# Two-layer hybrid attention and convolution network with routed expert layers

A Trainium2 kernel in raw Bass, and a series of changes to it. Each change is traced through the code, then its result is given.

The kernel runs two layers, each with an attention and convolution part followed by sixteen routed experts that work in blocks of 64 slots, and every engine has its own program tied to the others by semaphores and, except for the sync engine, phase barriers. The sync engine streams weight units through a ring of six slots, counted by `ring_full` and `ring_free`. In the expert loop the Pool engine gathers token rows into `xg`, the tensor engine transposes them into PSUM bank `B_XT`, a copy brings them to `xT`, and the two hidden products go to `B_W13`. The activation engine makes `sg`, the vector engine makes `gg`, and the second product in `B_W2` is copied one block later to `ym`, from which Pool scatters rows into `yD[l]` by the indices in `sidx`. The counts `xt_full`, `xt_rdy`, `y_rdy` and `scat` rise block by block, and the first two scatters carry only `NO_ROW` indices because the output side runs behind the gather.

## The inputs

The reference program's inputs, by name, type and shape:

~~~text
x: float32 [1, 256, 1024]
c: float32 [1, 1024]
ctx: float32 [1, 256, 1024]
c_ctx: float32 [1024]
w_ada: float32 [2, 1024, 6144]
b_ada: float32 [2, 6144]
g_mix: float32 [2, 1024]
w_in: float32 [2, 1024, 2560]
diff_lambda: float32 [2, 4, 64]
diff_norm_g: float32 [2, 128]
attn_sink: float32 [2, 4]
conv_w: float32 [2, 31, 256]
conv_b: float32 [2, 256]
conv_ln_g: float32 [2, 256]
conv_ln_b: float32 [2, 256]
w_out: float32 [2, 1024, 1024]
g_ffn: float32 [2, 1024]
router_w: float32 [1024, 16]
router_bias: float32 [16]
w1: float32 [2, 16, 1024, 512]
w3: float32 [2, 16, 1024, 512]
w2: float32 [2, 16, 512, 1024]
g_final: float32 [1024]
~~~

## The kernel

This version passes the check below. Parts that the changes do not touch are left out, as marked.

~~~python
import math
from contextlib import ExitStack
import concourse.bass as bass
import numpy as np
from concourse import mybir
P = 128
D = 1024
KD = D // P
S_LAT = 256
S_CTX = 256
TOK = S_LAT + S_CTX
TILES = TOK // P
DEPTH = 2
GRID_W = 64
HD = 64
BLK_A, BLK_B = 4, 2
BLK = BLK_A + BLK_B
VW = 512 + 128
CH = 256
KCONV = 31
PADC = KCONV // 2
E_N, E_G, E_F = 16, 4, 512
SLOT = 64
JMAX = TOK // SLOT
EPS = 1e-6
BIG = 1e30
NO_ROW = 1 << 20
WINDOW = 128
CHUNK = 512
ADA_N = 6 * D // CHUNK
IN_N = 5
OUT_N = D // CHUNK
UNITS = ADA_N + IN_N + OUT_N + 3 * E_N
RING = 6
C_ID, C_TRI, C_ONE = 0, 128, 256
C_ROPE = 384
C_MASK = C_ROPE + 2 * 128
C_I16 = C_MASK + 2 * 256
C_I4 = C_I16 + 16
C_TOK = C_I4 + 4
C_W = C_TOK + TILES
def routed(l):
    return TOK if l < DEPTH - 1 else S_LAT
def lambda_init(l):
    return 0.8 - 0.6 * math.exp(-0.3 * l)
# ... lines 46 to 68 left out
    def put(key, banks=range(8), bank=None):
        if bank is None:
            name = tuple(banks)
            bank = name[turn.get(name, 0) % len(name)]
            turn[name] = turn.get(name, 0) + 1
        plan[key] = (bank, uses[bank])
        uses[bank] += 1
# ... lines 76 to 118 left out
def in_jobs(l):
    q_tiles = TILES if l == 0 else 2
    return ([("uc", f) for f in (2, 3, 0, 1)] + [("ka", t) for t in range(TILES)] + [("b", t) for t in range(TILES)]
            + [("va", t) for t in range(TILES)] + [("qa", t) for t in range(q_tiles)])
def units_of(l):
    return [(i, u) for i in range(TILES if l == 0 else 2) for u in range(BLK)]
def t_jobs(l):
    return [(n, m) for n, (_, u) in enumerate(units_of(l)) for m in range(1 if u < BLK_A else 2)]
# ... lines 127 to 139 left out
def hybrid_moe_kernel(nc, A):
    fp32, i32 = mybir.dt.float32, mybir.dt.int32
    ALU, ACT, AX = mybir.AluOpType, mybir.ActivationFunctionType, mybir.AxisListType
    PLAN, USES = bank_plan()
    ctx = ExitStack()
    with ctx:
        def sb(name, shape, dt=fp32):
            return ctx.enter_context(nc.sbuf_tensor(name, shape, dt))
        def sem(name):
            return ctx.enter_context(nc.semaphore(name))
        def sems(name, n):
            return [sem(f"{name}_{k}") for k in range(n)]
        ring = sb("ring", [P, RING, KD, CHUNK])
        X = sb("X", [P, TILES, D])
        HT = sb("HT", [P, KD, TOK])
        gate = sb("gate", [P, 2, D])
        cst = sb("cst", [P, C_W])
        SC = sb("SC", [P, KD, 32])
        PC = sb("PC", [P, DEPTH, 15])
        NC = sb("NC", [P, DEPTH, 5])
        CW = sb("CW", [P, 2, DEPTH * KCONV])
# ... lines 161 to 165 left out
        AB = sb("AB", [P, 2, 2, KD])
        MCOL = sb("MCOL", [P, 2, 2, KD])
# ... lines 168 to 180 left out
        AW = 2560 + 2 * 3072 + 1024 + 1144 + 1024 + 3840
        area = sb("area", [P, AW])
        at = [0]
        def cut(width, start=None):
            if start is not None:
                at[0] = start
            piece = area[:, at[0]:at[0] + width]
            at[0] += width
            assert at[0] <= AW, at[0]
            return piece
        V = cut(TILES * VW, 0).rearrange("p (t w) -> p t w", t=TILES)
        qT = cut(BLK * TOK).rearrange("p (b t) -> p b t", b=BLK)
        kT = cut(BLK * TOK).rearrange("p (b t) -> p b t", b=BLK)
        G = cut(2 * TOK).rearrange("p (c t) -> p c t", c=2)
        ZP_AT = at[0]
# ... lines 196 to 198 left out
        PB = cut(2048, S1).rearrange("p (b m k) -> p b m k", b=2, m=2)
        aT = cut(1024).rearrange("p (b k) -> p b k", b=2)
        O = [cut(BLK * P), area[:, ZP_AT:ZP_AT + BLK * P]]
        RT = cut(1024, S1).rearrange("p (b k) -> p b k", b=2)
        ST = cut(1024).rearrange("p (b k) -> p b k", b=2)
        bias12 = cut(1024).rearrange("p (b k) -> p b k", b=2)
        mst = cut(512)
        YS = cut(TILES * D, 0).rearrange("p (t d) -> p t d", t=TILES)
        bias0 = cut(512)
        mst0 = cut(512)
        PR = cut(128)
        CR = cut(128)
        CRS = cut(128)
        CWR = cut(256)
        DL = cut(DEPTH * 4 * HD).rearrange("p (l a d) -> p l a d", l=DEPTH, a=4)
        DLP = cut(DEPTH * 2 * HD).rearrange("p (l a d) -> p l a d", l=DEPTH, a=2)
        MR = cut(128)
        SI = cut(512).bitcast(i32)
        BC = cut(2 * 2 * D, 0).rearrange("p (c v d) -> p c v d", c=2, v=2)
        GF = cut(D)
# ... lines 219 to 221 left out
        R_AT = at[0]
        RW = 64
        def rt_tile(width):
            return cut(width)
        e_s, e_b, e_v, e_t, e_eq = (rt_tile(RW).rearrange("p (t e) -> p t e", e=E_N) for _ in range(5))
        oh = [rt_tile(RW).rearrange("p (t e) -> p t e", e=E_N) for _ in range(2)]
        MM = rt_tile(RW).rearrange("p (t e) -> p t e", e=E_N)
# ... lines 229 to 236 left out
        ROWI = rt_tile(2 * TILES).bitcast(i32).rearrange("p (k t) -> p k t", k=2)
# ... lines 238 to 243 left out
        DR = cut(4).bitcast(i32)
# ... lines 245 to 247 left out
        YM_AT = at[0]
# ... lines 249 to 253 left out
        Y = cut(2 * TILES * D // 2, 0).rearrange("p (k b d) -> p k b d", k=2, b=2)
        GFIN = cut(D, 4096)
        ps = ctx.enter_context(nc.psum_tensor("ps", [P, 8, CHUNK], fp32))
        B_XT, B_GT, B_W13, B_W2 = 0, 1, 2, 3
        modD = nc.dram_tensor("mod_rows", [DEPTH, 2, 6 * D], fp32).ap()
        h2D = [nc.dram_tensor(f"h2_rows_{l}", [routed(l), D], fp32).ap() for l in range(DEPTH)]
        yD = [nc.dram_tensor(f"expert_rows_{l}", [2 * routed(l), D], fp32).ap() for l in range(DEPTH)]
        slotD = [nc.dram_tensor(f"slot_rows_{l}", [SLOT * E_N * JMAX, 4], i32).ap() for l in range(DEPTH)]
# ... lines 262 to 310 left out
        init_m = sems("expert_buffers_filled", DEPTH)
        gath = sems("tokens_gathered", DEPTH)
        xt_full = sems("xT_product", DEPTH)
        xt_rdy = sems("xT_copied", DEPTH)
        gt_full = sems("gT_product", DEPTH)
        gt_rdy = sems("gT_copied", DEPTH)
        w13_full = sems("w13_product", DEPTH)
        si_rdy = sems("silu_made", DEPTH)
        g_rdy = sems("hidden_made", DEPTH)
        w2_full = sems("w2_product", DEPTH)
        y_rdy = sems("y_copied", DEPTH)
        scat = sems("y_scattered", DEPTH)
        y_in = sems("y_in", DEPTH)
        comb = sems("y_added", DEPTH)
        pool_chain = sem("pool_chain")
        gidx_set = sems("gather_rows_set", DEPTH)
        sidx_set = sems("scatter_rows_set", DEPTH)
        pe_passed = sem("pe_waits_passed")
        pool_passed = sem("pool_waits_passed")
        fin_ss = sem("final_squares")
        fin_rs = sem("final_rstd")
        fin_g = sem("final_gain_in")
        fin_o = sem("final_made")
        stored = sem("output_stored")
        def bank(key):
            return ps[:, PLAN[key][0], :]
        def claim(pe, key):
            b, u = PLAN[key]
            if u:
                pe.wait_ge(evict[b], u)
        def made(ins, key):
            ins.then_inc(full[PLAN[key][0]], 1)
        def wait_made(e, key):
            b, u = PLAN[key]
            e.wait_ge(full[b], u + 1)
        def taken(ins, key):
            ins.then_inc(evict[PLAN[key][0]], 1)
        def wait_taken(e, key):
            b, u = PLAN[key]
            e.wait_ge(evict[b], u + 1)
        def barrier(e, n):
            e.drain().then_inc(phase, 1)
            e.wait_ge(phase, 4 * n)
        def hold(e, semaphore, value, passed):
            e.wait_ge(semaphore, value)
            e.sem_inc(passed, 1)
        def bar(l, k):
            return 6 * l + k
# ... lines 359 to 361 left out
        U_ADA = [0, 1, 2, 3] + [4 + IN_N + k for k in range(8)]
        U_IN = {"uc": 4, "ka": 5, "b": 6, "va": 7, "qa": 8}
        IN_COL = {"qa": 0, "ka": 1, "va": 2, "b": 3, "uc": 4}
        U_OUT = 4 + IN_N + 8
        U_MOE = U_OUT + OUT_N
        def slot(l, n):
            return (UNITS * l + n) % RING
        def use(l, n):
            return (UNITS * l + n) // RING
        def arrived(e, l, n):
            e.wait_ge(ring_full[slot(l, n)], 16 * (use(l, n) + 1))
        w_ada_v = A["w_ada"].rearrange("l (k p) n -> l p k n", p=P)
        w_in_v = A["w_in"].rearrange("l (k p) n -> l p k n", p=P)
        w_out_v = A["w_out"].rearrange("l (k p) n -> l p k n", p=P)
        w13_v = [A[w].rearrange("l e (k p) n -> l e p k n", p=P) for w in ("w1", "w3")]
        w2_v = A["w2"].rearrange("l e (k p) n -> l e p k n", p=P)
        block = ctx.enter_context(nc.Block())
        @block.sync
        def _(sp):
            def load(l, n, src):
                if use(l, n):
                    sp.wait_ge(ring_free[slot(l, n)], use(l, n))
                sp.dma_start(ring[:, slot(l, n)], src).then_inc(ring_full[slot(l, n)], 16)
            sp.dma_start(X[:, 0:2], A["x"].rearrange("b (t p) d -> p (b t) d", p=P)).then_inc(x_in, 16)
            sp.dma_start(X[:, 2:4], A["ctx"].rearrange("b (t p) d -> p (b t) d", p=P)).then_inc(x_in, 16)
            for l in range(DEPTH):
                order = sorted([(U_ADA[j], w_ada_v[l, :, :, j * CHUNK:(j + 1) * CHUNK]) for j in range(ADA_N)]
                               + [(U_IN[s], w_in_v[l, :, :, IN_COL[s] * CHUNK:(IN_COL[s] + 1) * CHUNK]) for s in U_IN]
                               + [(U_OUT + h, w_out_v[l, :, :, h * CHUNK:(h + 1) * CHUNK]) for h in range(OUT_N)],
                               key=lambda x: x[0])
                for n, src in order:
                    load(l, n, src)
                with sp.Fori(0, E_N // 2) as i:
                    for q in range(2):
                        e = 2 * i + q
                        for w in range(3):
                            n = U_MOE + 3 * q + w
                            sp.wait_ge(ring_free[slot(l, n)], i + use(l, n))
                            dst = ring[:, slot(l, n)]
                            if w < 2:
                                src = w13_v[w][l, bass.ds(e, 1)].squeeze(0)
                            else:
                                src = w2_v[l, bass.ds(e, 1)].squeeze(0)
                                dst = dst.rearrange("p k n -> p (k n)").rearrange("p (k n) -> p k n", k=4)
                            sp.dma_start(dst, src).then_inc(ring_full[slot(l, n)], 16)
        @block.gpsimd
        def _(pool):
            g = nc.gpsimd
            chain = [0]
            def link(ins):
                chain[0] += 1
                ins.then_inc(pool_chain, 1)
                pool.wait_ge(pool_chain, chain[0])
            g.memset(half[:], -0.5)
            g.memset(SC[:], 0.0)
            sv = SI.rearrange("p (r w) -> p r w", w=4)
            link(g.memset(sv, 0))
            g.memset(sv[:, :, 1:2], NO_ROW)
            pool.drain().then_inc(setup, 1)
            pool.wait_ge(setup, 1)
            for l in range(DEPTH):
                pool.dma_start(slotD[l].rearrange("(p r) w -> p (r w)", p=SLOT), SI[0:SLOT, :]).then_inc(si_out, 16)
            def rsqrt(out, s_, m_, n):
                link(g.tensor_scalar(m_, s_, 1.0 / n, EPS, ALU.mult, ALU.add))
                return g.tensor_tensor(out, m_, half[:].to_broadcast(list(out.shape)), ALU.pow)
            for l in range(DEPTH):
                nq = TILES if l == 0 else 2
                conds = 2 if l == 0 else 1
                def load_bias(dst, q):
                    for j in range(4):
                        col = (4 * q + j) * CHUNK
                        pool.dma_start(dst[32 * j:32 * j + 32, :],
                                       A["b_ada"][l:l + 1, col:col + CHUNK].broadcast_to([32, CHUNK])).then_inc(bias_in[l], 16)
                def store_mod(src, q):
                    pool.wait_ge(mod_sb[l], q + 1)
                    for j in range(4):
                        col = (4 * q + j) * CHUNK
                        pool.dma_start(modD[l, :, col:col + CHUNK], src[32 * j:32 * j + 2, :]).then_inc(mod_out[l][q], 16)
                load_bias(bias0, 0)
                pool.wait_ge(ss_done[l], 1)
# ... lines 442 to 449 left out
                barrier(pool, bar(l, 1))
                g.memset(zpad[:, :, :, 0:PADC], 0.0)
                g.memset(zpad[:, :, :, PADC + S_LAT:], 0.0).then_inc(pads[l], 1)
                load_bias(bias12[:, 0], 1)
                load_bias(bias12[:, 1], 2)
                store_mod(mst, 1)
                store_mod(mst, 2)
                for q in (1, 2):
                    pool.wait_ge(mod_out[l][q], 64)
                barrier(pool, bar(l, 2))
                for cnd in range(conds):
                    pool.dma_start(gate[:, cnd], modD[l, cnd:cnd + 1, 2 * D:3 * D].broadcast_to([P, D])).then_inc(gate_in[l], 16)
                for i in range(nq):
# ... lines 463 to 473 left out
                for k in range(2):
                    for i in range(nq):
                        pool.indirect_dma_start(slotD[l], bass.IndirectOffsetOnAxis(ap=ROWI[:, k, i:i + 1], axis=0),
                                                PLi[:, k, i, :], None).then_inc(slot_out[l], 16)
                pool.wait_ge(slot_out[l], 16 * 2 * nq)
                pool.dma_start(TBi[0:SLOT, :], slotD[l].rearrange("(p r) w -> p (r w)", p=SLOT)).then_inc(tb_in[l], 16)
                barrier(pool, bar(l, 4))
                for cnd in range(conds):
                    pool.dma_start(gate[:, cnd], modD[l, cnd:cnd + 1, 5 * D:6 * D].broadcast_to([P, D])).then_inc(gate_in[l], 16)
                g.memset(DR[0:SLOT, :], NO_ROW)
                g.memset(ym[0:SLOT, :], 0.0)
                pool.drain().then_inc(init_m[l], 1)
                pool.wait_ge(tb_in[l], 16)
                pool.wait_ge(h2_out[l], 16 * nq)
                done = pool.alloc_register(f"pool_blocks_{l}")
                pool.reg_mov(done, 0)
                def scatter(b):
                    g.tensor_copy(sidx[0:SLOT, :], DR[0:SLOT, bass.ds((b + 2) % 4, 1)]).then_inc(sidx_set[l], 1)
                    hold(pool, sidx_set[l], b + 1, pool_passed)
                    pool.indirect_dma_start(yD[l], bass.IndirectOffsetOnAxis(ap=sidx[0:SLOT, :], axis=0), ym[0:SLOT, :], None,
                                            bounds_check=2 * routed(l) - 1, oob_is_err=False).then_inc(scat[l], 16)
                def step(col):
                    b = pool.snap(done)
                    hold(pool, xt_full[l], b + 1, pool_passed)
                    pool.reg_add(done, done, 1)
                    g.tensor_copy(gidx[0:SLOT, :], TBi[0:SLOT, bass.ds(4 * col, 1)]).then_inc(gidx_set[l], 1)
                    g.tensor_copy(DR[0:SLOT, bass.ds(b % 4, 1)], TBi[0:SLOT, bass.ds(4 * col + 1, 1)]).then_inc(gidx_set[l], 1)
                    hold(pool, gidx_set[l], 2 * b + 2, pool_passed)
                    pool.indirect_dma_start(xg[0:SLOT, :], None, h2D[l], bass.IndirectOffsetOnAxis(ap=gidx[0:SLOT, :], axis=0)).then_inc(gath[l], 16)
                    hold(pool, y_rdy[l], b + 1, pool_passed)
                    scatter(b)
                with pool.Fori(0, E_N) as e:
                    blocks = pool.value_load(nb[0:1, bass.ds(e, 1)], min_val=0, max_val=JMAX)
                    step(e * JMAX)
                    with pool.If(blocks > 1):
                        with pool.Fori(1, blocks) as j:
                            step(e * JMAX + j)
                b = pool.snap(done)
                hold(pool, y_rdy[l], b + 1, pool_passed)
                scatter(b)
                hold(pool, y_rdy[l], b + 2, pool_passed)
                scatter(b + 1)
                hold(pool, scat[l], 16 * b + 32, pool_passed)
                barrier(pool, bar(l, 5))
                y_v = yD[l].rearrange("(k t p) d -> p k t d", k=2, p=P)
# ... lines 519 to 530 left out
        def _(act):
# ... lines 532 to 534 left out
            def par(dst, src):
                act.dma_start(dst, src).then_inc(par_in, 16)
# ... lines 537 to 542 left out
            par(CWR[0:DEPTH * KCONV, :], A["conv_w"].rearrange("l k c -> (l k) c"))
            par(DL.rearrange("p l a d -> p (l a d)"),
                A["diff_lambda"].rearrange("l a d -> (l a d)").rearrange("(o n) -> o n", o=1).broadcast_to([P, DEPTH * 4 * HD]))
            par(rw[:], A["router_w"].rearrange("(k p) e -> p k e", p=P))
            par(rb[:], A["router_bias"].rearrange("(o n) -> o n", o=1).broadcast_to([P, E_N]))
            par(sink[:].rearrange("p l h -> p (l h)"), A["attn_sink"].rearrange("l h -> (l h)").rearrange("(o n) -> o n", o=1).broadcast_to([P, DEPTH * 4]))
            act.wait_ge(par_in, 16 * N_PAR)
            s.activation(CRS[0:16, :], CR[0:16, :], ACT.Silu).then_inc(c_silu, 1)
            act.wait_ge(lam_sum, 1)
            s.activation(lamx[:], lamx[:], ACT.Exp).then_inc(lam_exp, 1)
            for l in range(DEPTH):
                nq = TILES if l == 0 else 2
                n_ln = TOK if l == 0 else S_LAT
                if l == 0:
                    act.wait_ge(x_in, 32)
                for t in range(TILES):
                    last = s.activation(YS[:, t], X[:, t], ACT.Square, accum_out=ss[:, t:t + 1])
                last.then_inc(ss_done[l], 1)
                act.wait_ge(ab_done[l], 1)
                for q in range(1, 8, 2):
# ... lines 563 to 565 left out
                    for a in range(2):
                        last = s.activation(HT[:, kk + a, cnd * 256:cnd * 256 + 256], bank(key)[:, a * 256:a * 256 + 256], ACT.Identity,
                                            bias=AB[:, cnd, 0, kk + a:kk + a + 1], scale=AB[:, cnd, 1, kk + a:kk + a + 1])
                    taken(last, key)
                barrier(act, bar(l, 1))
                staged = [j for j in in_jobs(l) if j[0] in ("ka", "b", "qa")]
                def st_free(job):
                    k = staged.index(job)
                    if k >= 2:
                        wait_made(act, ("inT", l) + staged[k - 2])
                def copy_T(job):
                    seg, t = job
                    key = ("inT", l) + job
                    wait_made(act, key)
                    src = bank(key).rearrange("p (b t) -> p b t", b=4)
                    cols = slice(t * P, (t + 1) * P)
                    if seg == "b":
                        if t < 2 or l == 0:
                            s.activation(qT[:, 4:6, cols], src[:, 0:2], ACT.Identity)
                        last = s.activation(kT[:, 4:6, cols], src[:, 2:4], ACT.Identity)
                    else:
                        last = s.activation((qT if seg == "qa" else kT)[:, 0:4, cols], src, ACT.Identity)
                    taken(last, key)
                prev = None
                for job in in_jobs(l):
# ... lines 591 to 598 left out
                    elif seg == "va":
                        wait_made(act, key)
                        taken(s.activation(V[:, t, 0:512], bank(key), ACT.Identity), key)
                    elif seg in ("ka", "qa") and t >= 2:
                        wait_made(act, key)
                        st_free(job)
                        taken(s.activation(stg, bank(key), ACT.Identity), key)
                    elif seg == "b" and t >= 2:
                        wait_made(act, key)
                        st_free(job)
                        if l == 0:
                            s.activation(stg[:, 0:256], bank(key)[:, 0:256], ACT.Identity)
                        for a in range(2):
                            s.activation(stg[:, 256 + a * 64:].rearrange("p (j d) -> p j d", d=64)[:, 0::2],
                                         bank(key)[:, 256:384].rearrange("p (j d) -> p j d", d=64), ACT.Identity)
                        taken(s.activation(V[:, t, 512:640], bank(key)[:, 384:512], ACT.Identity), key)
                    if prev:
                        copy_T(prev)
                    prev = job if job in staged else None
                if prev:
                    copy_T(prev)
                act.wait_ge(ln_d[l], 1)
                s.activation(G[:, :, 0:n_ln], acc[:, :, 0:n_ln], ACT.Square).then_inc(ln_sq[l], 1)
                act.wait_ge(ln_v[l], 1)
                s.activation(G[:, 1, 0:n_ln], G[:, 0, 0:n_ln], ACT.Sqrt).then_inc(ln_r[l], 1)
                act.wait_ge(ln_n[l], 1)
                for c2 in range(2):
                    last = s.activation(G[:, c2, 0:n_ln], acc[:, c2, 0:n_ln], ACT.Exp, bias=NC[:, l, 2 + c2:3 + c2], scale=NC[:, l, c2:c2 + 1])
                last.then_inc(ln_e[l], 1)
                barrier(act, bar(l, 2))
                units, tj = units_of(l), t_jobs(l)
                def exps(n):
                    i, u = units[n]
                    kw = TOK if i < 2 else S_CTX
                    b = n % 2
                    act.wait_ge(nm_done[l], n + 1)
# ... lines 635 to 649 left out
                def copy_aT(k):
                    n, m = tj[k]
                    kw = TOK if units[n][0] < 2 else S_CTX
                    key = ("T", l, k)
                    wait_made(act, key)
                    if k >= 2:
                        wait_made(act, ("O", l, k - 2))
                    taken(s.activation(aT[:, k % 2, 0:kw], bank(key)[:, 0:kw], ACT.Identity), key)
                def mixed(i):
                    cols = slice(i * P, (i + 1) * P)
                    wait_made(act, ("MA", l, i))
                    taken(s.activation(HT[:, 0:4, cols], bank(("MA", l, i)).rearrange("p (b t) -> p b t", b=4), ACT.Identity,
                                       scale=NC[:, l, 4:5]), ("MA", l, i))
                    wait_made(act, ("MB", l, i))
                    taken(s.activation(HT[:, 4:6, cols], bank(("MB", l, i))[:, 0:256].rearrange("p (b t) -> p b t", b=2), ACT.Identity), ("MB", l, i))
# ... lines 665 to 672 left out
                def second(i):
                    act.wait_ge(x_add[l], i + 1)
                    s.activation(H2[:, i], X[:, i], ACT.Square, accum_out=ss[:, i:i + 1]).then_inc(ss2[l], 1)
                def route(i):
                    act.wait_ge(h2_done[l], i + 1)
                    act.dma_start(h2D[l].rearrange("(t p) d -> t p d", p=P)[i], H2[:, i]).then_inc(h2_out[l], 16)
                    for h in range(2):
                        key = ("h2T", l, i, h)
                        wait_made(act, key)
                        if i:
                            wait_made(act, ("rt", l, i - 1))
                        taken(s.activation(hTr[:, 4 * h:4 * h + 4], bank(key).rearrange("p (b t) -> p b t", b=4), ACT.Identity), key)
                    key = ("rt", l, i)
                    wait_made(act, key)
                    taken(s.activation(e_t[:, i], bank(key)[:, 0:E_N], ACT.Exp, scale=-1.0), key)
# ... lines 688 to 693 left out
                barrier(act, bar(l, 4))
                act.wait_ge(nb_ready[l], 1)
                done = act.alloc_register(f"act_blocks_{l}")
                act.reg_mov(done, 0)
                def step():
                    b = act.snap(done)
                    act.wait_ge(w13_full[l], b + 1)
                    s.activation(sg[0:SLOT, :], ps[0:SLOT, B_W13, :], ACT.Silu).then_inc(si_rdy[l], 1)
                    act.reg_add(done, done, 1)
                with act.Fori(0, E_N) as e:
                    blocks = act.value_load(nb[0:1, bass.ds(e, 1)], min_val=0, max_val=JMAX)
                    step()
                    with act.If(blocks > 1):
# ... lines 707 to 720 left out
        def _(dve):
# ... lines 722 to 743 left out
            for l in range(DEPTH):
# ... lines 745 to 748 left out
                def mod_rows(q, bias, dst):
                    key = ("ada", l, q)
                    wait_made(dve, key)
                    dve.wait_ge(bias_in[l], 64 * (1 if q == 0 else 3))
                    if q == 2:
                        dve.wait_ge(mod_out[l][1], 64)
                    taken(v.tensor_tensor(dst, bank(key), bias, ALU.add), key)
                    dve.drain().then_inc(mod_sb[l], 1)
# ... lines 757 to 792 left out
                def conv(n):
                    for _ in range(n):
                        next(taps, None)
# ... lines 796 to 850 left out
                for c2 in range(2):
                    last = v.scalar_tensor_tensor(acc[:, c2, 0:n_ln], bank(key)[:, 0:n_ln], -1.0 / CH, acc[:, c2, 0:n_ln], ALU.mult, ALU.add)
                taken(last, key)
                dve.drain().then_inc(ln_d[l], 1)
                mod_rows(1, bias12[:, 0], mst)
                key = ("var", l)
                wait_made(dve, key)
                taken(v.tensor_scalar(G[:, 0, 0:n_ln], bank(key)[:, 0:n_ln], 1.0 / CH, EPS, ALU.mult, ALU.add), key)
                dve.drain().then_inc(ln_v[l], 1)
                dve.wait_ge(ln_r[l], 1)
                v.reciprocal(G[:, 1, 0:n_ln], G[:, 1, 0:n_ln])
                dve.drain()
                for c2 in range(2):
                    last = v.tensor_tensor(acc[:, c2, 0:n_ln], acc[:, c2, 0:n_ln], G[:, 1, 0:n_ln], ALU.mult)
                last.then_inc(ln_n[l], 1)
                mod_rows(2, bias12[:, 1], mst)
                dve.wait_ge(ln_e[l], 1)
                v.tensor_scalar(G[:, :, 0:n_ln], G[:, :, 0:n_ln], 1.0, None, ALU.add)
                for c2 in range(2):
                    v.tensor_scalar(acc[:, c2, 0:n_ln], acc[:, c2, 0:n_ln], PC[:, l, 11 + c2:12 + c2], PC[:, l, 13 + c2:14 + c2], ALU.mult, ALU.add)
                dve.drain()
                v.reciprocal(G[:, :, 0:n_ln], G[:, :, 0:n_ln])
                dve.drain()
                wait_made(dve, ("in", l) + in_jobs(l)[-1])
                v.tensor_tensor(HT[:, 6:8, 0:n_ln], acc[:, :, 0:n_ln], G[:, :, 0:n_ln], ALU.mult)
                barrier(dve, bar(l, 2))
                units, tj = units_of(l), t_jobs(l)
                def maxima(n):
                    i, u = units[n]
                    kw = TOK if i < 2 else S_CTX
                    b = n % 2
                    pair = ps[:, 2 * b:2 * b + 2, :]
                    for m in range(2):
                        wait_made(dve, ("S", l, n, m))
# ... lines 885 to 904 left out
                def probs(n):
# ... lines 906 to 915 left out
                    else:
                        dve.wait_ge(ex_done[l], sum(1 for _, x_ in units[:n + 1] if x_ >= BLK_A))
                        v.tensor_tensor(sums[:, b], sums[:, b], es[:, b], ALU.add)
                        dve.drain()
                        v.reciprocal(rec[:, n % 4], sums[:, b]).then_inc(pr_done[l], 1)
                def take_o(k):
                    n, m = tj[k]
# ... lines 923 to 934 left out
                def head_norm(i):
                    dve.wait_ge(o_rs[l], i + 1)
                    oa = O[i % 2][:, 0:512].rearrange("p (h d) -> p h d", h=4)
                    v.tensor_tensor(oa, oa, rs4[:, i % 2].unsqueeze(2).to_broadcast([P, 4, P]), ALU.mult).then_inc(o_done[l], 1)
                for st_ in attention_steps(l):
                    if st_[0] == "S":
# ... lines 941 to 952 left out
                def add_out(i):
                    cnd = i // 2
                    if i == 0:
                        dve.wait_ge(gate_in[l], 16 * conds)
                    for h in range(OUT_N):
                        key = ("wo", l, i, h)
                        wait_made(dve, key)
                        taken(v.tensor_tensor(tmp[:, h], bank(key), gate[:, cnd, h * CHUNK:(h + 1) * CHUNK], ALU.mult), key)
                    dve.drain()
                    v.tensor_tensor(X[:, i], X[:, i], tmp.rearrange("p b k -> p (b k)"), ALU.add)
                    dve.drain().then_inc(x_add[l], 1)
                def make_h2(i):
                    cnd = i // 2
                    dve.wait_ge(rs2[l], i + 1)
                    v.scalar_tensor_tensor(H2[:, i], X[:, i], rstd[:, i:i + 1], BC[:, cnd, 1], ALU.mult, ALU.mult)
                    dve.drain()
                    v.tensor_tensor(H2[:, i], H2[:, i], BC[:, cnd, 0], ALU.add).then_inc(h2_done[l], 1)
# ... lines 970 to 978 left out
                def T3(x_, n=E_N):
                    return x_[:, 0:nq]
                def over(x_, n):
                    return x_[:, 0:nq].unsqueeze(2).to_broadcast([P, nq, n])
                def consts(c0, n):
                    return cst[:, c0:c0 + n].unsqueeze(1).to_broadcast([P, nq, n])
# ... lines 985 to 1006 left out
                def first_max(val, n, c_iota, mxv, eq, cand, low, out):
                    v.tensor_reduce(mxv[:, 0:nq], T3(val), AX.X, ALU.max)
                    dve.drain()
                    v.tensor_tensor(T3(eq), T3(val), over(mxv, n), ALU.is_ge)
                    dve.drain()
                    v.scalar_tensor_tensor(T3(cand), T3(eq), -float(n), consts(c_iota, n), ALU.mult, ALU.add)
                    dve.drain()
                    v.tensor_reduce(low[:, 0:nq], T3(cand), AX.X, ALU.min)
                    dve.drain()
                    v.tensor_tensor(T3(out), T3(cand), over(low, n), ALU.is_equal)
                    dve.drain()
# ... lines 1018 to 1054 left out
                dve.drain()
                v.tensor_scalar(nbi[0:1, :], nbi[0:1, :], float(SLOT - 1), None, ALU.add)
                v.tensor_scalar(ji[:, :, 0:nq], rki[:, :, 0:nq], 6, None, ALU.arith_shift_right)
                v.tensor_scalar(pi[:, :, 0:nq], rki[:, :, 0:nq], SLOT - 1, None, ALU.bitwise_and)
                dve.drain()
                v.tensor_scalar(nb[0:1, :], nbi[0:1, :], 6, None, ALU.arith_shift_right)
# ... lines 1061 to 1065 left out
                v.tensor_scalar(ROWI[:, :, 0:nq], rowf[:, :, 0:nq], float(E_N * JMAX), None, ALU.add)
                dve.drain().then_inc(pl_done[l], 1)
                barrier(dve, bar(l, 4))
                dve.drain().then_inc(nb_ready[l], 1)
                dve.wait_ge(init_m[l], 1)
                dve.wait_ge(tb_in[l], 16)
                dve.sem_inc(y_rdy[l], 1)
                done = dve.alloc_register(f"dve_blocks_{l}")
                dve.reg_mov(done, 0)
                def copy_gT(b):
                    dve.wait_ge(gt_full[l], b)
                    v.tensor_copy(gT.rearrange("p k s -> p (k s)"), ps[:, B_GT, 0:4 * SLOT]).then_inc(gt_rdy[l], 1)
                def copy_y(b):
                    dve.wait_ge(w2_full[l], b)
                    dve.wait_ge(scat[l], 16 * b + 16)
                    v.tensor_copy(ym[0:SLOT, 0:CHUNK], ps[0:SLOT, B_W2, :])
                    v.tensor_copy(ym[0:SLOT, CHUNK:D], ps[SLOT:P, B_W2, :]).then_inc(y_rdy[l], 1)
                def step(col, first=False):
                    b = dve.snap(done)
                    dve.wait_ge(xt_full[l], b + 2)
                    v.tensor_copy(xT.rearrange("p k s -> p (k s)"), ps[:, B_XT, :]).then_inc(xt_rdy[l], 1)
                    if not first:
                        copy_gT(b)
                    dve.wait_ge(si_rdy[l], b + 1)
                    v.scalar_tensor_tensor(gg[0:SLOT, :], sg[0:SLOT, :], TBf[0:SLOT, bass.ds(4 * col + 2, 1)], ps[SLOT:P, B_W13, :],
                                           ALU.mult, ALU.mult).then_inc(g_rdy[l], 1)
                    if first:
                        dve.wait_ge(scat[l], 16)
                        dve.sem_inc(y_rdy[l], 1)
                    else:
                        copy_y(b)
                    dve.reg_add(done, done, 1)
                def expert(e, first=False):
                    blocks = dve.value_load(nb[0:1, bass.ds(e, 1)], min_val=0, max_val=JMAX)
                    step(e * JMAX, first)
                    with dve.If(blocks > 1):
                        with dve.Fori(1, blocks) as j:
                            step(e * JMAX + j)
# ... lines 1104 to 1126 left out
        def _(pe):
            t_ = nc.tensor
            def mm(out, lhsT, rhs, first, last_):
                return t_.matmul(out, lhsT, rhs, start=first, stop=last_)
            pe.wait_ge(cst_in, 16)
# ... lines 1132 to 1140 left out
            def ada(l, q):
                key = ("ada", l, q)
                claim(pe, key)
                for j in range(4):
                    arrived(pe, l, U_ADA[4 * q + j])
                for k in range(KD):
                    for j in range(4):
                        last = mm(bank(key)[32 * j:32 * j + 32, :], SC[:, k], ring[:, slot(l, U_ADA[4 * q + j]), k], k == 0, k == KD - 1)
                made(last, key)
                for j in range(4):
                    pe.drain().then_inc(ring_free[slot(l, U_ADA[4 * q + j])], 1)
            for l in range(DEPTH):
# ... lines 1153 to 1169 left out
                def transposes(job):
                    key = ("inT", l) + job
                    wait_taken(pe, ("in", l) + job)
                    claim(pe, key)
                    stg = ST[:, staged.index(job) % 2]
                    for b in range(2 if job[0] == "b" and job[1] >= 2 and l else 0, 4):
                        last = t_.transpose(bank(key)[:, b * P:(b + 1) * P], stg[:, b * P:(b + 1) * P], ident)
                    made(last, key)
# ... lines 1178 to 1300 left out
                def gT_product(b, free=()):
                    hold(pe, g_rdy[l], b, pe_passed)
                    for k in range(4):
                        last = t_.transpose(ps[:, B_GT, k * SLOT:(k + 1) * SLOT], gg[0:SLOT, k * P:(k + 1) * P], ident[0:SLOT, 0:SLOT])
                        if k < len(free):
                            last.then_inc(ring_free[free[k]], 1)
                    last.then_inc(gt_full[l], 1)
                def w2_product(b, sl, until=None):
                    pe.wait_ge(gt_rdy[l], b)
                    pe.wait_ge(y_rdy[l], b + 1)
                    if until is not None:
                        pe.wait_ge(ring_full[sl], until)
                    w = ring[:, sl].rearrange("p k n -> p (k n)").rearrange("p (k n) -> p k n", k=4)
                    for k in range(4):
                        for h in range(2):
                            last = mm(ps[64 * h:64 * h + 64, B_W2, :], gT[:, k], w[:, k, h * CHUNK:(h + 1) * CHUNK], k == 0, k == 3)
                    last.then_inc(w2_full[l], 1)
                def step(slots, prev_slot, waits, free=(), first=False):
                    b = pe.snap(done)
                    hold(pe, gath[l], 16 * b + 16, pe_passed)
                    for k in range(KD):
                        last = t_.transpose(ps[:, B_XT, k * SLOT:(k + 1) * SLOT], xg[0:SLOT, k * P:(k + 1) * P], ident[0:SLOT, 0:SLOT])
                        if k < len(free):
                            last.then_inc(ring_free[free[k]], 1)
                    last.then_inc(xt_full[l], 1)
                    if not first:
                        gT_product(b)
                    pe.wait_ge(xt_rdy[l], b + 1)
                    if waits:
                        for q in range(2):
                            pe.wait_ge(ring_full[slots[q]], waits[q])
                    for k in range(KD):
                        for h in range(2):
                            last = mm(ps[64 * h:64 * h + 64, B_W13, :], xT[:, k], ring[:, slots[h], k], k == 0, k == KD - 1)
                    last.then_inc(w13_full[l], 1)
                    if not first:
                        w2_product(b, prev_slot, waits[2] if waits else None)
                    pe.reg_add(done, done, 1)
                def expert(i, q, first=False):
                    e = 2 * i + q
                    n = [U_MOE + 3 * q + w for w in range(3)]
                    sl = [slot(l, x_) for x_ in n]
                    waits = [16 * (use(l, x_) + i) + 16 for x_ in n[:2]]
                    before = n[0] - 1
                    waits.append(16 * (use(l, before) + i) + 16)
                    free = []
                    if not first:
                        free = [slot(l, n[0] - 3), slot(l, n[0] - 2)]
                        if not (isinstance(i, int) and e < 2):
                            free.append(slot(l, n[0] - 4))
                    blocks = pe.value_load(nb[0:1, bass.ds(e, 1)], min_val=0, max_val=JMAX)
                    step(sl, slot(l, before), waits, free, first)
                    with pe.If(blocks > 1):
                        hold(pe, ring_full[sl[2]], 16 * (use(l, n[2]) + i) + 16, pe_passed)
                        with pe.Fori(1, blocks):
                            step(sl, sl[2], None)
                expert(0, 0, True)
                expert(0, 1)
                with pe.Fori(1, E_N // 2) as i:
                    for q in range(2):
# ... lines 1361 to 1363 left out
                gT_product(b, [slot(l, n15), slot(l, n15 + 1), slot(l, n15 - 1)])
                w2_product(b, slot(l, n15 + 2), 16 * use(l, n15 + 2) + 16)
                pe.drain().then_inc(ring_free[slot(l, n15 + 2)], 1)
                barrier(pe, bar(l, 5))
                barrier(pe, bar(l, 6))
N_PAR = 2 + 5 * DEPTH + 5
_NAMES = ["x", "c", "ctx", "c_ctx", "w_ada", "b_ada", "g_mix", "w_in", "diff_lambda", "diff_norm_g", "attn_sink", "conv_w", "conv_b",
          "conv_ln_g", "conv_ln_b", "w_out", "g_ffn", "router_w", "router_bias", "w1", "w3", "w2", "g_final"]
def kernel(**inputs):
    import concourse.bacc as bacc
    from concourse.bass_utils import run_bass_kernel_spmd
    nc = bacc.Bacc("TRN2", target_bir_lowering=False, num_devices=1)
    arrays, A = {}, {}
    for name in _NAMES:
        a = np.ascontiguousarray(inputs[name])
        arrays[f"in_{name}"] = a
        A[name] = nc.dram_tensor(f"in_{name}", a.shape, mybir.dt.from_np(a.dtype), kind="ExternalInput").ap()
    arrays["in_cst"] = constants()
    A["cst"] = nc.dram_tensor("in_cst", arrays["in_cst"].shape, mybir.dt.float32, kind="ExternalInput").ap()
    A["out"] = nc.dram_tensor("out", (1, S_LAT, D), mybir.dt.float32, kind="ExternalOutput").ap()
# ... lines 1384 to 1386 left out
~~~

## The check

Each version is built for the chip and then run in the instruction-level simulator with its race detector on. The run must end, and the outputs must be finite and agree with the reference within bounds. A version can fail by a data race (a PSUM bank conflict among them), a semaphore race, a deadlock, NaN or inf, wrong values, a read of memory that it has not written, or a refusal by the build. The simulator fills memory that was never written with NaN and refuses most reads of bytes that still belong to an earlier tile.

## Change 1, to the kernel above

~~~diff
--- before.py
+++ after.py
@@ -415,14 +415,16 @@
             g.memset(half[:], -0.5)
             g.memset(SC[:], 0.0)
             sv = SI.rearrange("p (r w) -> p r w", w=4)
-            link(g.memset(sv, 0))
+            g.memset(sv, 0)
+            pool.drain()
             g.memset(sv[:, :, 1:2], NO_ROW)
             pool.drain().then_inc(setup, 1)
             pool.wait_ge(setup, 1)
             for l in range(DEPTH):
                 pool.dma_start(slotD[l].rearrange("(p r) w -> p (r w)", p=SLOT), SI[0:SLOT, :]).then_inc(si_out, 16)
             def rsqrt(out, s_, m_, n):
-                link(g.tensor_scalar(m_, s_, 1.0 / n, EPS, ALU.mult, ALU.add))
+                g.tensor_scalar(m_, s_, 1.0 / n, EPS, ALU.mult, ALU.add)
+                pool.drain()
                 return g.tensor_tensor(out, m_, half[:].to_broadcast(list(out.shape)), ALU.pow)
             for l in range(DEPTH):
                 nq = TILES if l == 0 else 2
~~~

The change replaces the `pool_chain` increment and wait of `link` with `pool.drain()` after the zeroing memset of `sv` and after the `tensor_scalar` in `rsqrt`. Two things are to be checked: whether in `rsqrt` all of `m_` is written before the `ALU.pow` instruction reads it, and whether the zeroing of `sv` has finished on every core before the `NO_ROW` memset writes the same words.

`rsqrt` issues `g.tensor_scalar(m_, s_, 1.0 / n, EPS, ALU.mult, ALU.add)`, then `pool.drain()`, then the `ALU.pow` instruction that reads `m_`. Consecutive Pool instructions alone would not hold the cores together, because each core starts its share of the next one as soon as its own share is done. A drain waits until the engine is fully idle (the Trainium skill, "PSUM — Partial Sum Buffer"), and a Pool instruction ends only when its writes have landed for all eight cores. All of `m_` is therefore in SBUF when the power is taken.

`g.memset(sv, 0)` writes all four words of every row of `SI`, and `g.memset(sv[:, :, 1:2], NO_ROW)` writes word 1 again. The first new drain stands between them, so the zeros have landed on every core first and `NO_ROW` is the last value. `pool.drain().then_inc(setup, 1)` with its wait still puts both in front of the DMA into `slotD[l]`. `chain[0]` grows only inside `link`, so two call sites fewer leave no threshold without its increment.

Verdict: it passes the check.

Result: the version passed the check.

## Change 2, to the kernel above

~~~diff
--- before.py
+++ after.py
@@ -1069,7 +1069,7 @@
                 dve.drain().then_inc(nb_ready[l], 1)
                 dve.wait_ge(init_m[l], 1)
                 dve.wait_ge(tb_in[l], 16)
-                dve.sem_inc(y_rdy[l], 1)
+                dve.sem_inc(y_rdy[l], 2)
                 done = dve.alloc_register(f"dve_blocks_{l}")
                 dve.reg_mov(done, 0)
                 def copy_gT(b):
@@ -1089,10 +1089,7 @@
                     dve.wait_ge(si_rdy[l], b + 1)
                     v.scalar_tensor_tensor(gg[0:SLOT, :], sg[0:SLOT, :], TBf[0:SLOT, bass.ds(4 * col + 2, 1)], ps[SLOT:P, B_W13, :],
                                            ALU.mult, ALU.mult).then_inc(g_rdy[l], 1)
-                    if first:
-                        dve.wait_ge(scat[l], 16)
-                        dve.sem_inc(y_rdy[l], 1)
-                    else:
+                    if not first:
                         copy_y(b)
                     dve.reg_add(done, done, 1)
                 def expert(e, first=False):
~~~

The change raises the vector engine's opening increment of `y_rdy[l]` from 1 to 2 and removes the first step's wait on `scat[l]` and its increment. Two things are to be checked: whether `scatter(1)` may rewrite `sidx` without that wait for `scatter(0)`, and whether every later threshold on `y_rdy[l]` still stands for a finished `copy_y` into `ym`.

Pool's first step issues `scatter(0)`: a copy of `DR` column 2 into `sidx`, then an indirect DMA that takes its rows from `sidx` and raises `scat[l]` to 16. Its second step waits for `y_rdy[l]` at 2 and issues `scatter(1)`, whose `g.tensor_copy` rewrites `sidx`. With `dve.sem_inc(y_rdy[l], 2)` that count stands before the vector engine's first step. The other waits in between are on `gidx_set[l]`, which counts Pool copies, and on `xt_full[l]`, which counts transposes. None covers the DMA of `scatter(0)`, whose only signal is `scat[l]`. The write to `sidx` therefore races with that DMA's read.

The later thresholds keep their meaning. `copy_y(1)` waits for 32 on `scat[l]` and raises `y_rdy[l]` to 3, and in general `copy_y(b)` raises it to `b + 2`, as each later scatter expects.

A chip would not be harmed here: `DR` columns 2 and 3 both still hold `NO_ROW` from the memset, so the rewrite stores the same words. The required order is nevertheless missing.

Verdict: it fails with a data race.

Result: the version failed with a data race.

~~~text
RaceCondition: Single-core race (core 0)
WRITE(area) without proper synchronization with prior op READ(area) that updates y_scattered_0 to 16, but this WRITE only waited on y_scattered_0 >= 0.
Prior Instruction I-409 :  PL DMACopy out=[dt.float32@expert_rows_0_set:[[1024, 1024], [1, 1024]]] in=[dt.float32@area_set+1792:[[15736, 64], [1, 1024]], dt.int32@area_set+12581:[[15736, 64], [1, 1]], R[Pool_val_1023_407]] queue=qPoolDynamic mode=Copy oob_is_err=False cce_op=AluOpType.bypass single_packet=False ant_dge_precooked=False  update:S[y_scattered_0]+=16
Current Instruction I-461 :  PL TensorCopy out=[dt.int32@area_set+12581:[[15736, 64], [1, 1]]] in=[dt.int32@area_set:R[Pool_tmp_470][[15736, 64], [1, 1]]]  update:S[scatter_rows_set_0]++1
~~~

## Change 3, to the kernel above

~~~diff
--- before.py
+++ after.py
@@ -488,17 +488,17 @@
                 done = pool.alloc_register(f"pool_blocks_{l}")
                 pool.reg_mov(done, 0)
                 def scatter(b):
-                    g.tensor_copy(sidx[0:SLOT, :], DR[0:SLOT, bass.ds((b + 2) % 4, 1)]).then_inc(sidx_set[l], 1)
-                    hold(pool, sidx_set[l], b + 1, pool_passed)
+                    g.tensor_copy(sidx[0:SLOT, :], DR[0:SLOT, bass.ds((b + 2) % 4, 1)])
+                    pool.drain()
                     pool.indirect_dma_start(yD[l], bass.IndirectOffsetOnAxis(ap=sidx[0:SLOT, :], axis=0), ym[0:SLOT, :], None,
                                             bounds_check=2 * routed(l) - 1, oob_is_err=False).then_inc(scat[l], 16)
                 def step(col):
                     b = pool.snap(done)
                     hold(pool, xt_full[l], b + 1, pool_passed)
                     pool.reg_add(done, done, 1)
-                    g.tensor_copy(gidx[0:SLOT, :], TBi[0:SLOT, bass.ds(4 * col, 1)]).then_inc(gidx_set[l], 1)
-                    g.tensor_copy(DR[0:SLOT, bass.ds(b % 4, 1)], TBi[0:SLOT, bass.ds(4 * col + 1, 1)]).then_inc(gidx_set[l], 1)
-                    hold(pool, gidx_set[l], 2 * b + 2, pool_passed)
+                    g.tensor_copy(gidx[0:SLOT, :], TBi[0:SLOT, bass.ds(4 * col, 1)])
+                    g.tensor_copy(DR[0:SLOT, bass.ds(b % 4, 1)], TBi[0:SLOT, bass.ds(4 * col + 1, 1)])
+                    pool.drain()
                     pool.indirect_dma_start(xg[0:SLOT, :], None, h2D[l], bass.IndirectOffsetOnAxis(ap=gidx[0:SLOT, :], axis=0)).then_inc(gath[l], 16)
                     hold(pool, y_rdy[l], b + 1, pool_passed)
                     scatter(b)
~~~

The change replaces the `gidx_set` and `sidx_set` increments and their `hold` calls in the pool engine's `scatter` and `step` with `pool.drain()`. Two things are to be checked: whether `gidx` and `sidx` are fully written before the indirect DMAs read them as offsets, and whether nothing depends on the `pool_passed` increments that those `hold` calls made.

In `step` the two `g.tensor_copy` instructions fill `gidx` and one column of `DR`; `pool.drain()` follows, and only then the indirect DMA into `xg`. In `scatter` the drain stands likewise between the copy into `sidx` and the DMA. A drain waits for the whole engine to be idle, and a Pool copy is complete only when its writes have landed, so both index columns are written before use. They are also safe to rewrite: `gidx` is rewritten after `xt_full[l]` reaches `b + 2`, behind the transposes that waited for block `b`'s gather. `sidx` is rewritten by `scatter(b)` at `y_rdy[l]` of `b + 1`, which the vector engine reaches only after `scat[l]` is `16 * b`; for `b = 1` that is `dve.wait_ge(scat[l], 16)`.

`hold` makes a `wait_ge` and then `e.sem_inc(passed, 1)`. Apart from its definition, `pool_passed` appears in the printed code only as an argument of `hold`, and no printed line waits on it. The waits on `gidx_set` and `sidx_set` go together with their increments, so no threshold is left unreachable. The holds on `xt_full[l]` and `y_rdy[l]` remain.

Verdict: it passes the check.

Result: the version passed the check.

## Change 4, on top of change 3

~~~diff
--- before.py
+++ after.py
@@ -322,9 +322,6 @@
         scat = sems("y_scattered", DEPTH)
         y_in = sems("y_in", DEPTH)
         comb = sems("y_added", DEPTH)
-        pool_chain = sem("pool_chain")
-        gidx_set = sems("gather_rows_set", DEPTH)
-        sidx_set = sems("scatter_rows_set", DEPTH)
         pe_passed = sem("pe_waits_passed")
         pool_passed = sem("pool_waits_passed")
         fin_ss = sem("final_squares")
@@ -382,8 +379,6 @@
                 if use(l, n):
                     sp.wait_ge(ring_free[slot(l, n)], use(l, n))
                 sp.dma_start(ring[:, slot(l, n)], src).then_inc(ring_full[slot(l, n)], 16)
-            sp.dma_start(X[:, 0:2], A["x"].rearrange("b (t p) d -> p (b t) d", p=P)).then_inc(x_in, 16)
-            sp.dma_start(X[:, 2:4], A["ctx"].rearrange("b (t p) d -> p (b t) d", p=P)).then_inc(x_in, 16)
             for l in range(DEPTH):
                 order = sorted([(U_ADA[j], w_ada_v[l, :, :, j * CHUNK:(j + 1) * CHUNK]) for j in range(ADA_N)]
                                + [(U_IN[s], w_in_v[l, :, :, IN_COL[s] * CHUNK:(IN_COL[s] + 1) * CHUNK]) for s in U_IN]
@@ -407,22 +402,19 @@
         @block.gpsimd
         def _(pool):
             g = nc.gpsimd
-            chain = [0]
-            def link(ins):
-                chain[0] += 1
-                ins.then_inc(pool_chain, 1)
-                pool.wait_ge(pool_chain, chain[0])
             g.memset(half[:], -0.5)
             g.memset(SC[:], 0.0)
             sv = SI.rearrange("p (r w) -> p r w", w=4)
-            link(g.memset(sv, 0))
+            g.memset(sv, 0)
+            pool.drain()
             g.memset(sv[:, :, 1:2], NO_ROW)
             pool.drain().then_inc(setup, 1)
             pool.wait_ge(setup, 1)
             for l in range(DEPTH):
                 pool.dma_start(slotD[l].rearrange("(p r) w -> p (r w)", p=SLOT), SI[0:SLOT, :]).then_inc(si_out, 16)
             def rsqrt(out, s_, m_, n):
-                link(g.tensor_scalar(m_, s_, 1.0 / n, EPS, ALU.mult, ALU.add))
+                g.tensor_scalar(m_, s_, 1.0 / n, EPS, ALU.mult, ALU.add)
+                pool.drain()
                 return g.tensor_tensor(out, m_, half[:].to_broadcast(list(out.shape)), ALU.pow)
             for l in range(DEPTH):
                 nq = TILES if l == 0 else 2
@@ -453,6 +445,9 @@
                 load_bias(bias12[:, 0], 1)
                 load_bias(bias12[:, 1], 2)
                 store_mod(mst, 1)
+                pool.wait_ge(ln_v[l], 1)
+                n_ln = TOK if l == 0 else S_LAT
+                g.tensor_tensor(G[:, 1, 0:n_ln], G[:, 0, 0:n_ln], half[:].to_broadcast([P, n_ln]), ALU.pow).then_inc(ln_r[l], 1)
                 store_mod(mst, 2)
                 for q in (1, 2):
                     pool.wait_ge(mod_out[l][q], 64)
@@ -546,6 +541,8 @@
             par(rw[:], A["router_w"].rearrange("(k p) e -> p k e", p=P))
             par(rb[:], A["router_bias"].rearrange("(o n) -> o n", o=1).broadcast_to([P, E_N]))
             par(sink[:].rearrange("p l h -> p (l h)"), A["attn_sink"].rearrange("l h -> (l h)").rearrange("(o n) -> o n", o=1).broadcast_to([P, DEPTH * 4]))
+            act.dma_start(X[:, 0:2], A["x"].rearrange("b (t p) d -> p (b t) d", p=P)).then_inc(x_in, 16)
+            act.dma_start(X[:, 2:4], A["ctx"].rearrange("b (t p) d -> p (b t) d", p=P)).then_inc(x_in, 16)
             act.wait_ge(par_in, 16 * N_PAR)
             s.activation(CRS[0:16, :], CR[0:16, :], ACT.Silu).then_inc(c_silu, 1)
             act.wait_ge(lam_sum, 1)
@@ -619,8 +616,6 @@
                     copy_T(prev)
                 act.wait_ge(ln_d[l], 1)
                 s.activation(G[:, :, 0:n_ln], acc[:, :, 0:n_ln], ACT.Square).then_inc(ln_sq[l], 1)
-                act.wait_ge(ln_v[l], 1)
-                s.activation(G[:, 1, 0:n_ln], G[:, 0, 0:n_ln], ACT.Sqrt).then_inc(ln_r[l], 1)
                 act.wait_ge(ln_n[l], 1)
                 for c2 in range(2):
                     last = s.activation(G[:, c2, 0:n_ln], acc[:, c2, 0:n_ln], ACT.Exp, bias=NC[:, l, 2 + c2:3 + c2], scale=NC[:, l, c2:c2 + 1])
@@ -697,6 +692,8 @@
                 act.reg_mov(done, 0)
                 def step():
                     b = act.snap(done)
+                    act.wait_ge(xt_full[l], b + 2)
+                    s.activation(xT.rearrange("p k s -> p (k s)"), ps[:, B_XT, :], ACT.Identity).then_inc(xt_rdy[l], 1)
                     act.wait_ge(w13_full[l], b + 1)
                     s.activation(sg[0:SLOT, :], ps[0:SLOT, B_W13, :], ACT.Silu).then_inc(si_rdy[l], 1)
                     act.reg_add(done, done, 1)
@@ -858,8 +855,6 @@
                 taken(v.tensor_scalar(G[:, 0, 0:n_ln], bank(key)[:, 0:n_ln], 1.0 / CH, EPS, ALU.mult, ALU.add), key)
                 dve.drain().then_inc(ln_v[l], 1)
                 dve.wait_ge(ln_r[l], 1)
-                v.reciprocal(G[:, 1, 0:n_ln], G[:, 1, 0:n_ln])
-                dve.drain()
                 for c2 in range(2):
                     last = v.tensor_tensor(acc[:, c2, 0:n_ln], acc[:, c2, 0:n_ln], G[:, 1, 0:n_ln], ALU.mult)
                 last.then_inc(ln_n[l], 1)
@@ -1069,7 +1064,7 @@
                 dve.drain().then_inc(nb_ready[l], 1)
                 dve.wait_ge(init_m[l], 1)
                 dve.wait_ge(tb_in[l], 16)
-                dve.sem_inc(y_rdy[l], 1)
+                dve.sem_inc(y_rdy[l], 2)
                 done = dve.alloc_register(f"dve_blocks_{l}")
                 dve.reg_mov(done, 0)
                 def copy_gT(b):
@@ -1082,17 +1077,12 @@
                     v.tensor_copy(ym[0:SLOT, CHUNK:D], ps[SLOT:P, B_W2, :]).then_inc(y_rdy[l], 1)
                 def step(col, first=False):
                     b = dve.snap(done)
-                    dve.wait_ge(xt_full[l], b + 2)
-                    v.tensor_copy(xT.rearrange("p k s -> p (k s)"), ps[:, B_XT, :]).then_inc(xt_rdy[l], 1)
                     if not first:
                         copy_gT(b)
                     dve.wait_ge(si_rdy[l], b + 1)
                     v.scalar_tensor_tensor(gg[0:SLOT, :], sg[0:SLOT, :], TBf[0:SLOT, bass.ds(4 * col + 2, 1)], ps[SLOT:P, B_W13, :],
                                            ALU.mult, ALU.mult).then_inc(g_rdy[l], 1)
-                    if first:
-                        dve.wait_ge(scat[l], 16)
-                        dve.sem_inc(y_rdy[l], 1)
-                    else:
+                    if not first:
                         copy_y(b)
                     dve.reg_add(done, done, 1)
                 def expert(e, first=False):
~~~

The change moves the `X` loads and `xT` copy to the activation engine, computes the value that `ln_r` signals by a pool `ALU.pow`, drops three semaphore groups, and opens `y_rdy[l]` at 2 without the first step's increment. Two things are to be checked: whether `scatter(1)` may reuse `sidx` without the removed `scat[l]` wait, and whether `xT` and `B_XT` stay ordered between the activation engine's copy and the tensor engine.

`y_rdy[l]` opens at 2, so the holds before `scatter(0)` and `scatter(1)` both pass. Between the DMA of `scatter(0)` and the copy of `scatter(1)` into `sidx`, Pool's second step fills `gidx` and `DR` and executes `pool.drain()`. The descriptors of a DMA issued from Pool are generated by Q7 cores (the Trainium skill, "GPSIMD Engine Reference"), and the indices in `sidx` are needed there to make the addresses; in this kernel the drain orders that read before the copy rewrites `sidx`. For `b` of 2 and above, `scatter(b)` waits for `b + 1`, which `copy_y(b - 1)` makes after `scat[l]` has reached `16 * b`. `copy_y(1)` also waits for 32, so both opening scatters have finished reading `ym`. Those two carry only `NO_ROW`, which lies above `bounds_check`, so they write no row of `yD[l]` and need no order there. Pool's new wait on `ln_v[l]` closes no circle: the vector engine runs `mod_rows(1, ...)` before it raises `ln_v[l]` and `mod_rows(2, ...)` after it waits for `ln_r[l]`, and Pool's two `store_mod` calls stand on the same sides.

The activation engine is now the only copier: it waits for `xt_full[l]` at `b + 2`, reads `B_XT` and raises `xt_rdy[l]` once per block. The tensor engine waits for `b + 1` before its `B_W13` matmuls, and the next block's transposes into `B_XT` follow. The next copy into `xT` waits for `b + 3`, carried by a transpose behind those matmuls, which complete in program order.

Verdict: it passes the check.

Result: the version passed the check.
